# Reordered Winograd operand preparation and first two column pairs in the FFN up-projection

A Trainium2 kernel in Tile, reviewed for correctness before it was run.

## The reference

~~~python
import math
import jax, jax.numpy as jnp
from jax import lax
import numpy as np
D_MODEL = 1024
BATCH = 1
SEQ = 1024
DEPTH = 1
CHUNK = 64
PLE_DIM = 256
ROPE_THETA = 10000.0
NORM_EPS = 1e-6
GLA_HEADS = 4
GLA_WIDTH = D_MODEL // 2
GLA_DK = GLA_WIDTH // 2 // GLA_HEADS
GLA_DV = GLA_WIDTH // GLA_HEADS
GLA_GATE_RANK = 16
GLA_GATE_NORM = 16.0
DIFF_HEADS = 4
DIFF_WIDTH = D_MODEL - GLA_WIDTH
DIFF_DV = DIFF_WIDTH // DIFF_HEADS
DIFF_DQK = DIFF_DV // 2
Q_BLOCK = 128
D_FF = 256 * ((8 * D_MODEL // 3 + 255) // 256)
CONV_W = 3
IN_SIZES = (GLA_HEADS * GLA_DK, GLA_HEADS * GLA_DK, GLA_WIDTH, GLA_WIDTH, GLA_GATE_RANK,
            DIFF_WIDTH, DIFF_WIDTH, DIFF_WIDTH)
IN_COLS = sum(IN_SIZES)
kernel_name = "hymba_gla_diffattn_convffn_ple"
def rms_norm(x, g):
    xf = x.astype(jnp.float32)
    y = xf * lax.rsqrt(jnp.mean(xf * xf, axis=-1, keepdims=True) + NORM_EPS)
    return (y * g.astype(jnp.float32)).astype(x.dtype)
def rope(x, pos):
    d = x.shape[-1]
    inv_freq = ROPE_THETA ** (-jnp.arange(0, d, 2, dtype=jnp.float32) / d)
    ang = pos.astype(jnp.float32)[..., None] * inv_freq
    cos, sin = jnp.cos(ang)[:, :, None, :], jnp.sin(ang)[:, :, None, :]
    xf = x.astype(jnp.float32)
    x1, x2 = xf[..., : d // 2], xf[..., d // 2:]
    return jnp.concatenate([x1 * cos - x2 * sin, x2 * cos + x1 * sin], axis=-1).astype(x.dtype)
def gla_mixer(q, k, v, g, a_low, w_a_up, b_a, norm_g):
    B, T = q.shape[:2]
    N = T // CHUNK
    H, dk, dv = GLA_HEADS, GLA_DK, GLA_DV
    qf = q.astype(jnp.float32).reshape(B, N, CHUNK, H, dk) * (dk ** -0.5)
    kf = k.astype(jnp.float32).reshape(B, N, CHUNK, H, dk)
    vf = v.astype(jnp.float32).reshape(B, N, CHUNK, H, dv)
    log_a = jax.nn.log_sigmoid((a_low @ w_a_up + b_a).astype(jnp.float32)) / GLA_GATE_NORM
    b = jnp.cumsum(log_a.reshape(B, N, CHUNK, H, dk), axis=2)
    b_last = b[:, :, -1:]
    eb, enb = jnp.exp(b), jnp.exp(-b)
    q_fwd = qf * eb
    a_fwd = jnp.einsum('bnthd,bnshd->bnhts', q_fwd, kf * enb)
    a_bwd = jnp.einsum('bnthd,bnshd->bnhts', qf * enb, kf * eb)
    tri = jnp.tril(jnp.ones((CHUNK, CHUNK), dtype=bool))
    a = jnp.where(tri, a_fwd, a_bwd)
    o_intra = jnp.einsum('bnhts,bnshv->bnthv', a, vf)
    d_state = jnp.einsum('bnshk,bnshv->bnhkv', kf * jnp.exp(b_last - b), vf)
    decay = jnp.exp(b_last[:, :, 0])
    def step(state, inp):
        dec, ds = inp
        return dec[..., None] * state + ds, state
    s0 = jnp.zeros((B, H, dk, dv), jnp.float32)
    _, s_prev = lax.scan(step, s0, (jnp.moveaxis(decay, 1, 0), jnp.moveaxis(d_state, 1, 0)))
    s_prev = jnp.moveaxis(s_prev, 0, 1)
    o_inter = jnp.einsum('bnthk,bnhkv->bnthv', q_fwd, s_prev)
    o = (o_intra + o_inter).reshape(B, T, H, dv)
    o = rms_norm(o, norm_g.reshape(H, dv)).reshape(B, T, H * dv)
    return (o * jax.nn.silu(g.astype(jnp.float32))).astype(q.dtype)
def diff_attention(q, k, v, pos, lam, lam_init, norm_g):
    B, T = q.shape[:2]
    H, dqk, dv = DIFF_HEADS, DIFF_DQK, DIFF_DV
    q = (rope(q.reshape(B, T, H * 2, dqk), pos) * (dqk ** -0.5)).reshape(B, T, H, 2, dqk)
    k = rope(k.reshape(B, T, H * 2, dqk), pos).reshape(B, T, H, 2, dqk)
    v = v.reshape(B, T, H, dv)
    outs = []
    for blk in range(T // Q_BLOCK):
        q0 = blk * Q_BLOCK
        k_end = q0 + Q_BLOCK
        s = jnp.einsum('bqhmd,bkhmd->bhmqk', q[:, q0:k_end], k[:, :k_end]).astype(jnp.float32)
        q_chunk = (q0 + jnp.arange(Q_BLOCK)) // CHUNK
        k_chunk = jnp.arange(k_end) // CHUNK
        mask = k_chunk[None, :] <= q_chunk[:, None]
        s = jnp.where(mask, s, jnp.float32(-1e30))
        pr = jax.nn.softmax(s, axis=-1)
        w = pr[:, :, 0] - lam * pr[:, :, 1]
        outs.append(jnp.einsum('bhqk,bkhd->bqhd', w.astype(v.dtype), v[:, :k_end]))
    o = jnp.concatenate(outs, axis=1)
    o = rms_norm(o, norm_g.reshape(H, dv)) * (1.0 - lam_init)
    return o.reshape(B, T, H * dv)
def conv_ffn(h, w_up, conv_w, conv_b, w_down):
    T = h.shape[1]
    u = h @ w_up
    up = jnp.pad(u, ((0, 0), (CONV_W - 1, 0), (0, 0)))
    c = conv_b + sum(up[:, j:j + T] * conv_w[j] for j in range(CONV_W))
    gate, val = jnp.split(c, 2, axis=-1)
    return (jax.nn.gelu(gate) * val) @ w_down
def setup_inputs(seed: int = 0) -> dict:
    key = jax.random.key(seed)
    ks = jax.random.split(key, 24)
    f32 = jnp.float32
    nrm = lambda k, shape, s: jax.random.normal(k, shape, f32) * s
    gain = lambda k, shape: 1.0 + 0.01 * jax.random.normal(k, shape, f32)
    x = jax.random.normal(ks[0], (BATCH, SEQ, D_MODEL), f32)
    p = jax.random.normal(ks[1], (DEPTH, BATCH, SEQ, PLE_DIM), f32)
    offsets = jax.random.randint(ks[2], (BATCH, 1), 0, 64, dtype=jnp.int32) * CHUNK
    positions = jnp.arange(SEQ, dtype=jnp.int32)[None, :] + offsets
    return {
        "x": x,
        "p": p,
        "positions": positions,
        "norm_mix": gain(ks[3], (DEPTH, D_MODEL)),
        "w_in": nrm(ks[4], (DEPTH, D_MODEL, IN_COLS), D_MODEL ** -0.5),
        "w_a_up": nrm(ks[5], (DEPTH, GLA_GATE_RANK, GLA_HEADS * GLA_DK), GLA_GATE_RANK ** -0.5),
        "b_a": nrm(ks[6], (DEPTH, GLA_HEADS * GLA_DK), 0.01),
        "gla_norm": gain(ks[7], (DEPTH, GLA_WIDTH)),
        "lam_q1": nrm(ks[8], (DEPTH, DIFF_DQK), 0.1),
        "lam_k1": nrm(ks[9], (DEPTH, DIFF_DQK), 0.1),
        "lam_q2": nrm(ks[10], (DEPTH, DIFF_DQK), 0.1),
        "lam_k2": nrm(ks[11], (DEPTH, DIFF_DQK), 0.1),
        "diff_norm": gain(ks[12], (DEPTH, DIFF_WIDTH)),
        "w_out": nrm(ks[13], (DEPTH, D_MODEL, D_MODEL), D_MODEL ** -0.5),
        "norm_ffn": gain(ks[14], (DEPTH, D_MODEL)),
        "w_up": nrm(ks[15], (DEPTH, D_MODEL, 2 * D_FF), D_MODEL ** -0.5),
        "conv_w": nrm(ks[16], (DEPTH, CONV_W, 2 * D_FF), CONV_W ** -0.5),
        "conv_b": nrm(ks[17], (DEPTH, 2 * D_FF), 0.01),
        "w_down": nrm(ks[18], (DEPTH, D_FF, D_MODEL), D_FF ** -0.5),
        "norm_ple": gain(ks[19], (DEPTH, D_MODEL)),
        "w_ple_gate": nrm(ks[20], (DEPTH, D_MODEL, D_MODEL), D_MODEL ** -0.5),
        "w_ple_proj": nrm(ks[21], (DEPTH, PLE_DIM, D_MODEL), PLE_DIM ** -0.5),
        "norm_final": gain(ks[22], (D_MODEL,)),
    }
def reference(x, p, positions, norm_mix, w_in, w_a_up, b_a, gla_norm, lam_q1, lam_k1, lam_q2, lam_k2,
              diff_norm, w_out, norm_ffn, w_up, conv_w, conv_b, w_down, norm_ple, w_ple_gate,
              w_ple_proj, norm_final):
    split_points = [int(s) for s in np.cumsum(IN_SIZES)[:-1]]
    h = x
    for i in range(DEPTH):
        u = rms_norm(h, norm_mix[i])
        z = u @ w_in[i]
        gq, gk, gv, gg, ga, dq, dk, dv = jnp.split(z, split_points, axis=-1)
        o_gla = gla_mixer(gq, gk, gv, gg, ga, w_a_up[i], b_a[i], gla_norm[i])
        lam_init = 0.8 - 0.6 * math.exp(-0.3 * i)
        lam = (jnp.exp(jnp.sum(lam_q1[i].astype(jnp.float32) * lam_k1[i].astype(jnp.float32)))
               - jnp.exp(jnp.sum(lam_q2[i].astype(jnp.float32) * lam_k2[i].astype(jnp.float32)))
               + lam_init)
        o_diff = diff_attention(dq, dk, dv, positions, lam, lam_init, diff_norm[i])
        h = h + jnp.concatenate([o_gla, o_diff], axis=-1) @ w_out[i]
        h = h + conv_ffn(rms_norm(h, norm_ffn[i]), w_up[i], conv_w[i], conv_b[i], w_down[i])
        gate = jax.nn.sigmoid(rms_norm(h, norm_ple[i]) @ w_ple_gate[i])
        h = h + gate * (p[i] @ w_ple_proj[i])
    return rms_norm(h, norm_final)
_first_inputs = setup_inputs
def setup_inputs(seed=0):
    import zlib
    import numpy as np
    out = dict(_first_inputs(seed))
    spreads = {}
    factors = {}
    for name, (base, spread) in spreads.items():
        noise = np.random.default_rng([zlib.crc32(name.encode()), seed]).standard_normal(out[name].shape)
        drawn = base * np.exp(spread * noise) if base else spread * noise
        out[name] = __import__('jax').numpy.asarray(drawn.astype(out[name].dtype))
    for name, factor in factors.items():
        out[name] = (out[name] * factor).astype(out[name].dtype)
    return out
_narrow_inputs = setup_inputs
def setup_inputs(seed=0):
    out = dict(_narrow_inputs(seed))
    wider = {'norm_mix': 5.88,
     'b_a': 12.0,
     'gla_norm': 12.0,
     'lam_k1': 12.0,
     'lam_q2': 12.0,
     'diff_norm': 12.0,
     'norm_ffn': 10.02,
     'conv_b': 10.16,
     'norm_ple': 12.0,
     'norm_final': 6.36}
    for name, times in wider.items():
        mean = out[name].mean()
        out[name] = (mean + times * (out[name] - mean)).astype(out[name].dtype)
    return out
_drawn_inputs = setup_inputs
def setup_inputs(seed=0):
    import zlib
    import numpy as np
    out = dict(_drawn_inputs(seed))
    spreads = {}
    factors = {'b_a': 3.093, 'lam_k1': 14.388, 'norm_ple': 3.348, 'lam_q2': 8.0, 'lam_k2': 5.631}
    for name, (base, spread) in spreads.items():
        noise = np.random.default_rng([zlib.crc32(name.encode()), seed]).standard_normal(out[name].shape)
        drawn = base * np.exp(spread * noise) if base else spread * noise
        out[name] = __import__('jax').numpy.asarray(drawn.astype(out[name].dtype))
    for name, factor in factors.items():
        out[name] = (out[name] * factor).astype(out[name].dtype)
    return out
~~~

## The kernel before

This version passed the check below.

Parts that the change does not touch are left out, as marked.

~~~python
import heapq
from contextlib import ExitStack
import concourse.bass as bass
import concourse.tile as tile
from concourse import mybir
from concourse.masks import make_identity
from concourse._compat import with_exitstack
F32 = mybir.dt.float32
F32R = mybir.dt.float32r
I32 = mybir.dt.int32
BF16 = mybir.dt.bfloat16
AF = mybir.ActivationFunctionType
ALU = mybir.AluOpType
AX = mybir.AxisListType
PSUM = bass.MemoryType.PSUM
P = 128
WARM = 9
FIRST = 1
GAK = 0
FILL = [10, 8, 6, 15, 12, 13, 6, 10, 12, 9, 7, 10, 10, 6, 7, 9, 11, 8]
SHARE = [1.19, 3.5999999999999996]
CV = 4
PARTS = ((0, 0, 512), (1, 0, 256), (1, 256, 512))
GLO = (0, 1)
M03 = 2
LATE = 1
EARLY = 5
PSC = 4
LASTQ = 6
WOD = 16.0
WOS = 2
SQA = 0
FILL_END = 4
ROWS = 6
PRI = [1, 2, 1, 4, 3, 2, 1, 1]
DEL = [1.5, 5.0, 4.0, 2.6]
LOW = ['wo2', 'pp', 'wpp']
T = 1024
D = 1024
KB = D // P
HALF = 512
NTB = T // P
CHUNK = 64
NCH = T // CHUNK
DFF = 2816
NJ = DFF // P
EPS = 1e-6
LAM_INIT = 0.2
R8 = 8.0 ** -0.5
NEG = -1e30
LN_EXP = "natural_log_exp_and_others"
RSQRT_SEED = 0x5F3759DF
MS_LIMIT = 2.0 ** 121
MAGIC = 12582912.0
# ... lines 55 to 58 left out
PI_SAFE = 3.1415925
HALF_PI = 1.5707963267948966
class Line:
    def __init__(self):
# ... lines 63 to 65 left out
        self.done, self.held, self.alias = {}, {}, {}
    def op(self, eng, cols, fn, prio=2, after=(), delay=0.0, key=None):
        self.n += 1
        key = key or self.n
# ... lines 70 to 111 left out
def kernel_body(ctx: ExitStack, tc: tile.TileContext, a, out, dbg=None):
# ... lines 113 to 123 left out
    cst = ctx.enter_context(tc.tile_pool(name="cst", bufs=1))
    dram = ctx.enter_context(tc.tile_pool(name="dram", bufs=1, space=bass.MemoryType.DRAM))
    wp = ctx.enter_context(tc.tile_pool(name="wp", bufs=2))
    xu = ctx.enter_context(tc.tile_pool(name="xu", bufs=16))
    sm = ctx.enter_context(tc.tile_pool(name="sm", bufs=3))
    def ctile(shape, dt=F32, name="c"):
        wcnt[0] += 1
        return wp.tile(shape, dt, name=f"{name}{wcnt[0]}", tag="c", bufs=2)
    ident = cst.tile([P, P], F32, name="ident")
    make_identity(nc, ident)
    ones_r = cst.tile([P, P], F32R, name="ones_r")
    ones_d = ones_r.bitcast(F32)
    col = cst.tile([P, 28], F32, name="col")
# ... lines 137 to 146 left out
    vec = cst.tile([P, 8 + 2 + 4 + 4 + 1 + 24], F32, name="vec")
# ... lines 148 to 150 left out
    dve.tensor_scalar(out=gffn, in0=gffn, scalar1=-0.5, scalar2=None, op0=ALU.mult)
    def after(ins):
        return tc.issue_after(ins.ins)
    def refine(y, ms, eps, tmp):
# ... lines 155 to 158 left out
    def xt(shape, dt=F32R):
        wcnt[0] += 1
        return xu.tile(shape, dt, name=f"xt{wcnt[0]}", tag="xu")
    def raw_tile(src, shape):
        t = wp.tile(shape, F32, name=f"raw{wcnt[0]}", tag="raw")
# ... lines 164 to 166 left out
    def load_w(src, shape, lo_eng=None, new=None):
        raw = raw_tile(src, shape)
        n = wcnt[0]
        if new is None:
            hi = wp.tile(shape, F32R, name=f"wh{n}", tag="w", bufs=8)
            lo = wp.tile(shape, F32R, name=f"wl{n}", tag="w", bufs=8)
# ... lines 173 to 176 left out
    qs_d = dram.tile([8, 2, 2, 32, T], F32, name="qs_d")
    ks_d = dram.tile([8, 2, 2, 32, T], F32, name="ks_d")
    dv_d = dram.tile([2, NTB, P, HALF], F32, name="dv_d")
    on_d = dram.tile([4, P, T], F32, name="on_d")
    pp_d = dram.tile([2, 4, P, 2, HALF], F32, name="pp_d")
    h1_d = dram.tile([2, 4, P, 2, HALF], F32, name="h1_d")
    h2_d = dram.tile([2, 4, P, 2, HALF], F32, name="h2_d")
    g_d = dram.tile([NJ, P, T], F32, name="g_d")
# ... lines 185 to 188 left out
    with ExitStack() as ph:
        ph.enter_context(tc.manual_schedule(engines={pe.engine, act.engine, dve.engine, pool.engine}))
        r1 = ph.enter_context(tc.tile_pool(name="r1", bufs=1, side="right"))
        pd = ph.enter_context(tc.tile_pool(name="pd", bufs=2, space=PSUM))
        pm = ph.enter_context(tc.tile_pool(name="pm", bufs=1, space=PSUM))
        pn = ph.enter_context(tc.tile_pool(name="pn", bufs=1, space=PSUM))
        line = Line()
        rstd = cst.tile([P, T], F32, name="rstd")
        cosr = r1.tile([P, T], F32, name="cosr")
        sinr = r1.tile([P, T], F32, name="sinr")
# ... lines 199 to 213 left out
        def prepare(k, delay=3.0, after=()):
# ... lines 215 to 221 left out
            def hi():
                for nm in ("wh", "wl"):
                    wcnt[0] += 1
                    hl.append(wp.tile(shape, F32R, name=f"{nm}{wcnt[0]}", tag="w", bufs=8))
# ... lines 226 to 229 left out
        def fm(k, h, evict):
# ... lines 231 to 236 left out
            ps = pd.tile([P, HALF], F32, name="psd", tag="d")
# ... lines 238 to 244 left out
        gvp = tc.alloc_tile_pool(name="gvp", bufs=1, side="right")
        with tc.tile_pool(name="st", bufs=1, side="right") as st:
            act.preload_act_table_set(LN_EXP)
            wps = pm.tile([P, HALF], F32, name="wps", tag="m")
            warm = st.tile([P, HALF], BF16, name="warm")
# ... lines 250 to 252 left out
            pb = tc.alloc_tile_pool(name="pb", bufs=4, space=PSUM)
            gv = gvp.tile([P, NTB, HALF], F32, name="gv")
            gar = st.tile([P, KB, 16], F32, name="gar")
            gaw = gvp.tile([P, KB, 32], F32R, name="gaw")
            wau = gvp.tile([96, 256], F32R, name="wau")
            war = st.tile([32, 256], F32, name="war")
            al = gvp.tile([96, T], F32R, name="al")
            acc = [st.tile([P, HALF], F32, name="acc", bufs=2) for _ in range(2)]
            gvw = []
            def chunk(h, kp, ax, aw):
                raw = st.tile([P, 2, HALF], F32, name="xraw", bufs=4)
                split_ = h == 0 and kp < FIRST
                if h == 0:
                    wraw = wp.tile([P, 2, HALF], F32, name=f"wraw{kp}", tag="raw")
                    wcnt[0] += 1
                    wh_, wl_ = (wp.tile([P, 2, HALF], F32R, name=f"{n}{wcnt[0]}", tag="w", bufs=8) for n in ("wh", "wl"))
# ... lines 269 to 294 left out
                def square():
                    sq.append(st.tile([P, 2, HALF], F32, name="sq", bufs=2))
# ... lines 297 to 319 left out
            angi = st.tile([P, T], I32, name="angi")
            sp.dma_start(angi, a["positions"].to_broadcast([P, T]))
            ang = st.tile([P, T], F32, name="ang")
# ... lines 323 to 339 left out
            lv = st.tile([P, 4, 64], F32, name="lv")
            sp.dma_start(lv, a["lam"].to_broadcast([P, 4, 64]))
            lp = st.tile([P, 2, 64], F32, name="lp")
            ls = st.tile([P, 2], F32, name="ls")
# ... lines 344 to 365 left out
            def norm(h, ms):
                rs = rstd[:, h * HALF:(h + 1) * HALF]
                tmp = st.tile([P, HALF], F32, name="ntmp", bufs=2)
# ... lines 369 to 379 left out
            def rows(h):
                line.need(("rs", h))
                rtm_ps = pn.tile([P, 4], F32, name="rtm_ps", tag="dsp")
# ... lines 383 to 390 left out
            def low_rank(h):
                line.need(("gaw",))
                ps = pd.tile([P, HALF], F32, name="psga", tag="d")
# ... lines 394 to 399 left out
                def first():
                    alr.append(st.tile([32, HALF], F32, name="alr"))
# ... lines 402 to 408 left out
            for h in range(2):
                g_ps = [pb.tile([P, HALF], F32, name=f"gps{i}", tag="gv") for i in range(4)]
# ... lines 411 to 424 left out
                ms = pm.tile([P, HALF], F32, name=f"ms{h}", tag="m")
# ... lines 426 to 442 left out
        with ExitStack() as gs:
            g = gs.enter_context(tc.tile_pool(name="g", bufs=1, side="right", reuse_waits="tile"))
            pa = gs.enter_context(tc.tile_pool(name="pa", bufs=1, space=PSUM))
            po = gs.enter_context(tc.tile_pool(name="po", bufs=2, space=PSUM))
            rmask = g.tile([P, HALF], BF16, name="rmask")
            pool.memset(rmask, 1.0)
            pool.memset(rmask.rearrange("p (c t) -> p c t", t=CHUNK)[:, :, 0:1], 0.0)
            bmask = g.tile([P, 2, P], I32, name="bmask")
# ... lines 451 to 454 left out
            zqk = {(nm, hp): g.tile([P, T], F32, name=f"{nm}{hp}") for hp in range(2) for nm in ("zk", "zq")}
            def rotary(pr, qk, k):
                dst = (qs_d, ks_d)[qk]
                for h in range(2):
                    cs = slice(h * HALF, (h + 1) * HALF)
                    t = {}
                    def new(i, t=t):
                        t[i] = r1.tile([P, HALF], F32, name=f"rt{i}", bufs=(2, 1, 1, 2)[i])
# ... lines 463 to 466 left out
                    def ev_b(ps, key, t=t, cs=cs, new=new):
# ... lines 468 to 471 left out
                        for x, i, k_ in ((0, 0, ka), (1, 3, kb_)):
                            r_ = {}
                            def hi(x=x, i=i, r_=r_):
                                if x == 0:
                                    wcnt[0] += 1
                                    t["h"] = wp.tile([P, 2, HALF], F32R, name=f"rh{wcnt[0]}", tag="c", bufs=2)
# ... lines 478 to 510 left out
            D_ = {}
            def decays(u):
# ... lines 513 to 515 left out
                def psx():
                    ps = pm.tile([P, HALF], F32, name="psx", tag="m")
# ... lines 518 to 520 left out
                    def tile_(nm, tag=None, bufs=1):
                        t[nm] = g.tile([P, HALF], F32, name=nm, tag=tag or nm, bufs=bufs)
# ... lines 523 to 525 left out
                    def expd():
                        d["dec"] = g.tile([P, 8], F32, name="dec", bufs=2)
# ... lines 528 to 558 left out
                def turned():
                    tp = pm.tile([P, 4, P], F32, name="tp", tag="m")
# ... lines 561 to 563 left out
                    def copy():
                        d["kdT"] = g.tile([P, 4, P], F32, name="kdT", bufs=2)
# ... lines 566 to 568 left out
            S = {0: None, 1: None}
            def mix(u, prev):
# ... lines 571 to 573 left out
                def scores(i):
                    ts_ = slice(i * P, (i + 1) * P)
                    qf, qb, kf, kbt = (d["t"][x] for x in ("eb", "enb", "kf", "kbt"))
                    if i == 0:
                        d["ap"] = pa.tile([P, 2, 2, 2, P], F32, name="ap")
# ... lines 579 to 584 left out
                    def fwd():
                        at[i] = g.tile([P, 2, P], F32, name="at", bufs=2)
# ... lines 587 to 593 left out
                def inner(i):
                    if i == 0:
                        o_ps.extend(po.tile([P, HALF], F32, name=f"o{e}", tag="o") for e in range(2))
# ... lines 597 to 607 left out
                def state(c):
                    i, ci = divmod(c % 8, 2)
                    ds = pn.tile([P, P], F32, name="dsp")
# ... lines 611 to 615 left out
                    def upd():
                        Sn = g.tile([P, P], F32, name="S", bufs=4)
# ... lines 618 to 624 left out
                def squared():
                    for e in range(2):
                        def sq(e=e):
                            d["sq", e] = g.tile([P, HALF], F32, name="gsq", bufs=2)
                            act.activation(d["sq", e], o_ps[e], AF.Square)
                        line.op("A", HALF, sq, 1, key=("gsq", u, e))
                def mean(e):
                    hd = 2 * hp + e
                    ms = pm.tile([P, HALF], F32, name="gms", tag="m")
# ... lines 634 to 637 left out
                    def sqr():
                        on[0] = g.tile([P, HALF], F32, name="onl" if e else "on", tag="sa" if e else "on")
# ... lines 640 to 693 left out
        yu = ctx.enter_context(tc.tile_pool(name="yu", bufs=16, reuse_waits="tile"))
        def yt(shape, dt=F32R):
            wcnt[0] += 1
            return yu.tile(shape, dt, name=f"yt{wcnt[0]}", tag="yu")
        def head_tile(hd, shape):
            return xt(shape) if hd % 2 else yt(shape)
        def stack(hd, src, parts, m):
            t = head_tile(hd, [P, T])
            if parts == (0, 1):
# ... lines 703 to 755 left out
    pd = ctx.enter_context(tc.tile_pool(name="pd2", bufs=2, space=PSUM, reuse_waits="tile"))
    pt = ctx.enter_context(tc.tile_pool(name="pt", bufs=1, space=PSUM, reuse_waits="tile"))
# ... lines 758 to 761 left out
    def proj2(h, sq_tile):
# ... lines 763 to 766 left out
        for fb in range(KB):
# ... lines 768 to 771 left out
            ps = pd.tile([P, HALF], F32, name="psw2", tag="d")
# ... lines 773 to 811 left out
    def wt(shape, dt=F32R):
        wcnt[0] += 1
        return wp.tile(shape, dt, name=f"wt{wcnt[0]}", tag="w", bufs=8)
    W = {}
    def raw_like(shape):
        wcnt[0] += 1
        return wp.tile(list(shape), F32, name=f"raw{wcnt[0]}", tag="raw")
    def raws_up(n, new=None):
        for i in range(2):
            t = (new or dtile)((P, KB, P))
            sp.dma_start(t, a["w_up"][n + i * NJ])
            W.setdefault(n, {})["raw", i] = t
    def parted(n, name, src, shape, new, prio, after, delay):
        cols = shape[1] * shape[2]
        hl = []
# ... lines 827 to 832 left out
    def two(new):
        return lambda: (new([P, KB, P]), new([P, KB, P]))
    def prep_a(n, prio=3, delay=0.0, new=None, after=()):
        parted(n, "a", lambda: W[n]["raw", 0], (P, KB, P), two(new or yt), prio, after, delay)
    def prep_b(n, prio=3, after=(), delay=0.0):
        def new():
            t = dtile((P, 2, 4, P), F32R)
            return t[:, 0], t[:, 1]
        parted(n, "b", lambda: W[n]["raw", 1][:, 4:8], (P, 4, P), new, prio, after, delay)
    def prep_cd(n, prio=3, after=(), delay=0.0, tmp=None, new=None, late=()):
        tmp = tmp or raw_like
        rg, rv = W[n]["raw", 0], W[n]["raw", 1]
        s_ = {}
        def s1():
            s_["c"] = tmp((P, KB, P))
            dve.tensor_add(s_["c"][:, 0:4], rv[:, 0:4], rv[:, 4:8])
# ... lines 849 to 860 left out
    with ExitStack() as ph:
        ap_ = ph.enter_context(tc.tile_pool(name="at1", bufs=1, side="right", reuse_waits="tile"))
        aq = ph.enter_context(tc.tile_pool(name="at2", bufs=1, side="right", reuse_waits="tile"))
        pS = ph.enter_context(tc.tile_pool(name="pS", bufs=2, space=PSUM, reuse_waits="tile"))
        po = ph.enter_context(tc.tile_pool(name="po2", bufs=1, space=PSUM, reuse_waits="tile"))
        nrow = ap_.tile([1, 2, 64], BF16, name="nrow")
# ... lines 867 to 869 left out
        pp, wpp = {}, {}
        def load_split(src, shape, new, delay, store, key, prio=4, via=None, wait=None):
            if via:
                raw = via(shape, F32)
# ... lines 874 to 883 left out
            for i, f in enumerate(two):
                mid = line.op("A", HALF, lambda f=f: do(f), prio, (wait,) if wait else (), delay + 0.5 * i)
                le, lo_ = ("G", pool) if key[0] in LOW else ("V", dve)
                line.op(le, HALF, lambda f=f: lo_.tensor_sub(f(hl[1]), f(raw), f(hl[0]).bitcast(F32)), prio, (mid,),
                        key=key if i else None)
        def diff_v_end(tb, ps):
# ... lines 890 to 897 left out
            def rest(i):
                nonlocal t
                if i == 0:
                    t = wp.tile([P, 2, HALF], F32R, name="dvt", tag="raw")
# ... lines 902 to 910 left out
        def score(w, hd, j, i, mp):
            qb = 2 * j + i
            W = (qb + 1) * P
            if mp == 0:
                w.append([sm.tile([P, 2], F32, name="ssum"), None])
# ... lines 916 to 919 left out
            s = pS.tile([P, T], F32, name="s")
# ... lines 921 to 928 left out
            nb = sm.tile([P, 1], F32, name="nb")
            p = aq.tile([P, T if mp else W], F32, name=f"p{mp}", tag="p1" if mp else f"p{W}", bufs=1)
            tw = W * 0.001
            rs = sm.tile([P, 2], F32, name="rsum") if mp else None
# ... lines 933 to 952 left out
        def turn(w, hd, j, kp):
            tp = pt.tile([P, HALF], F32, name="tp2", tag="t")
# ... lines 955 to 962 left out
            th = ap_.tile([P, HALF], F32R, name="th", bufs=2)
            tl = ap_.tile([P, HALF], F32R, name="tl", bufs=2)
# ... lines 965 to 985 left out
        def squares(hd, j, o):
            sq = ap_.tile([P, 256], F32, name="asq", tag="aon", bufs=4)
            osb = ap_.tile([P, 256], F32, name="osb", tag="aon", bufs=4)
# ... lines 989 to 992 left out
        def normed(hd, j, ms, osb, sq):
            line.need(("s", hd, j), ("o", hd, j))
            mm(ms, ones_d, sq, True, True)
            on = ap_.tile([P, 256], F32, name="aon", tag="aon", bufs=4)
            oc = slice(j * 256, (j + 1) * 256)
# ... lines 998 to 1005 left out
            for e, fn in (
# ... lines 1007 to 1016 left out
                k_ = line.op(e, 256, fn, 1, (k_,) if k_ else ())
            k_ = line.op("A", 256, lambda: act.copy(oh[:, oc], osb), PRI[4], (k_,))
            line.op("V", 256, lambda: dve.tensor_sub(ol[:, oc], osb, oh[:, oc].bitcast(F32)), 3, (k_,), key=("n", hd, j))
            issued.add((hd, j))
        def load_part(h):
            load_split(a["w_ple_proj"][h], [P, 2, HALF], yt, DEL[0], lambda hi, lo: wpp.update({h: (hi, lo)}),
                       ("wpp", h), PRI[2], yt)
            load_split(a["pT"][h], [P, 2, HALF], yt, DEL[1], lambda hi, lo: pp.update({h: (hi, lo)}), ("pp", h), PRI[2],
                       wait=("wpp", h))
        def residual(h, q):
# ... lines 1027 to 1029 left out
        def beside():
            wo = {}
            for tbs in ((0,), (1,), (2,), (3,), (4,), (5,), (6, 7)):
                line.need(*[("e", tb - 2) for tb in tbs if tb > 1])
                ps = [pd.tile([P, HALF], F32, name="pst", tag="d") for tb in tbs]
# ... lines 1035 to 1053 left out
            for h in range(2):
                r = residual(h, 0)
                for q in range(4):
                    for b in range(2):
                        fs = slice((2 * q + b) * P, (2 * q + b + 1) * P)
                        ps = pd.tile([P, HALF], F32, name="psw", tag="d")
# ... lines 1060 to 1077 left out
            for h, c in ((0, 0), (1, 0), (0, 1), (1, 1)):
                line.need(("pp", h), ("wpp", c))
                for q in (2 * c, 2 * c + 1):
                    r = wp.tile([P, 2, HALF], F32, name="ppo", tag="raw")
                    for b in range(2):
                        fs = slice((2 * (q % 2) + b) * P, (2 * (q % 2) + b + 1) * P)
                        ps = pd.tile([P, HALF], F32, name="psp", tag="d")
                        for k in range(2):
# ... lines 1086 to 1088 left out
                            if k < 1:
                                yield
                        def copy(h=h, q=q, b=b, ps=ps, r=r):
                            act.copy(r[:, b], ps)
                            if b:
                                sp.dma_start(pp_d[h, q], r)
                        line.op("A", 512, copy, PRI[6], key=("y", h, q, b))
                        yield
            raws_up(0, raw_like)
# ... lines 1098 to 1100 left out
            for _ in proj2(0, lambda q: aq.tile([P, 2, HALF], F32, name="sq3", tag=("p1024", "p1")[q % 2])):
# ... lines 1102 to 1135 left out
        om = po.tile([P, 2, 256], F32, name="oat")
        od = [[xt([P, T]) for i in range(2)]]
        load_head(1)
        run(work(FILL[0], 0))
        run(work(FILL[1], 1))
        last = None
        for n, (hd, j) in enumerate(steps):
            if n == 4:
                line.need(("e", 7))
                load_v(1, ROWS, NTB)
                od += [[xt([P, T]) for i in range(2)] for _ in range(3)]
                load_head(2)
                load_v(2)
# ... lines 1149 to 1151 left out
            if n == 12:
                for k in range(4):
                    load_split(a["w_out"][(4 + k) * P:(5 + k) * P, :], [P, D], wt, WOD + WOS * k,
                               lambda hi, lo, k=k: wo2.update({k: (hi, lo)}), ("wo2", k), 5, yt)
            parts = shares(work(FILL[n + 2], n + 2), SHARE + [1.5] * j)
            line.need(line.alias[hd, j, 0], line.alias[hd, j, 1])
# ... lines 1158 to 1179 left out
    fp = ph.enter_context(tc.tile_pool(name="fp", bufs=1, side="right", reuse_waits="tile"))
    cwt = fp.tile([P, 2 * NJ, 4], F32, name="cwt")
    sp.dma_start(cwt, a["conv"])
    dve.tensor_scalar(out=gfin, in0=gfin, scalar1=-0.5, scalar2=None, op0=ALU.mult)
    pu = tc.alloc_tile_pool(name="pu", bufs=5, space=PSUM, reuse_waits="tile")
    NP = 2
    def stile(shape=(P, T), dt=F32):
        wcnt[0] += 1
        return fp.tile(list(shape), dt, name=f"s{wcnt[0]}", tag="s", bufs=4)
    def dtile(shape=(P, T), dt=F32):
        wcnt[0] += 1
        return fp.tile(list(shape), dt, name=f"d{wcnt[0]}", tag="d", bufs=4)
    def operand(name, q, src, new, after, prio=1):
        hl = []
        U.setdefault(name, {})[q] = hl
        def hi():
            hl.extend((new([P, 2, HALF]), new([P, 2, HALF])))
            act.copy(hl[0], src())
        k_ = line.op("A", T, hi, prio, after)
        line.op("V", T, lambda: dve.tensor_sub(hl[1], src(), hl[0].bitcast(F32)), prio, (k_,), key=(name, q))
    def scaled(h, q, prio=1):
        k_ = None
        for b in range(2):
            fb = 2 * q + b
            k_ = line.op("V", HALF, lambda fb=fb: dve.scalar_tensor_tensor(
                out=hblk(h, fb), in0=hblk(h, fb), scalar=gffn[:, fb:fb + 1], in1=rstd[:, h * HALF:(h + 1) * HALF],
                op0=ALU.mult, op1=ALU.mult), prio, (("r", h),) + ((k_,) if k_ else ()), key=("x", h, q) if b else None)
    def sums():
        b11, b21, b12, b22 = hs[0][0:2], hs[0][2:4], hs[1][0:2], hs[1][2:4]
        t1 = {}
        for q in range(2):
            scaled(1, q, 0)
            def sub(q=q):
                t1[q] = xt([P, 2, HALF], F32)
                dve.tensor_sub(t1[q], b12[q], b11[q])
            line.op("V", T, sub, 0, (("x", 1, q),), key=("t1", q))
            operand("T1", q, lambda q=q: t1[q], xt, (("t1", q),))
        for q in range(2):
            scaled(1, 2 + q, 2)
            operand("B22", q, lambda q=q: b22[q], xt, (("x", 1, 2 + q),), 2)
        for q in range(2):
            line.op("V", T, lambda q=q: dve.tensor_sub(b12[q], b22[q], b12[q]), 3, (("t1", q), ("x", 1, 2 + q)), key=("t3", q))
            operand("T3", q, lambda q=q: b12[q], xt, (("t3", q), ("T1", 0), ("T1", 1)), 3)
        for q in range(2):
            line.op("V", T, lambda q=q: dve.tensor_add(b11[q], b12[q], b11[q]), 4, (("t3", q), ("B11", q)), key=("t2", q))
            operand("T2", q, lambda q=q: b11[q], xt, (("t2", q), *[(n, i) for n in ("B22", "T3") for i in range(2)]), 4)
        for q in range(2):
            line.op("V", T, lambda q=q: dve.tensor_sub(b21[q], b21[q], b11[q]), 5, (("t2", q), ("B21", q)), key=("t4", q))
        done4 = [(n, i) for n in ("t4", "T2") for i in range(2)]
        for q in range(2):
            operand("T4", q, lambda q=q: b21[q], yt, (*done4, *((("T4", 0), ("P3", 0), ("P7", 0)) if q else ())), 5)
    PRODUCTS = {"P1": ("a", 0, "B11"), "P2": ("a", 4, "B21"), "P3": ("d", 4, "B22"), "P4": ("b", 0, "T4"),
                "P5": ("c", 0, "T1"), "P6": ("c", 4, "T2"), "P7": ("d", 0, "T3")}
    last_read = []
    def bank(key):
# ... lines 1235 to 1237 left out
        return pu.tile([P, HALF], F32, name="psu", tag="u")
    def product(n, name, ps, more=False):
        w, c, u = PRODUCTS[name]
        line.need(("w", w, n))
# ... lines 1242 to 1250 left out
    S = {}
    def first_tile(n):
        S[n, 0] = stile()
    def evict1(n, x):
        def copy():
            first_tile(n)
            act.copy(S[n, 0][:, HALF:T], x)
        line.op("A", HALF, copy, 0, ((("cv", n - 2),) if n > 1 else ()) + ((("cg", n - 2),) if n > 1 else ()), key=("s1", n))
    def evict_c11(n, x):
        line.op("A", HALF, lambda: act.copy(S[n, 0][:, 0:HALF], x), 0, (("s1", n),), key=("C11", n))
    def add_to(n, i, lo, ps, key, after, src=None):
        def fn():
            if (n, i) not in S:
                S[n, i] = stile()
            o = S[n, i][:, lo:lo + HALF]
            j, l = src or (i, lo)
            dve.tensor_add(o, S[n, j][:, l:l + HALF], ps)
        line.op("V", HALF, fn, 0, after, key=key)
    def conv(n):
        c_ = {}
        last = 4 if n == NJ - 1 else 0
        def taps(i, name, after):
            blk = n + i * NJ
            def first():
                c_[i] = ctile([P, T])
                act.activation(c_[i], S[n, i], AF.Identity, scale=cwt[:, blk, 2:3], bias=cwt[:, blk, 3:4])
            k_ = line.op("A", T, first, 1 + last, after + ((("mul", n - 1),) if n else ()))
            for d in (1, 2):
                k_ = line.op("V", T * 1.05, lambda d=d: dve.scalar_tensor_tensor(
                    out=c_[i][:, d:T], in0=S[n, i][:, 0:T - d], scalar=cwt[:, blk, 2 - d:3 - d], in1=c_[i][:, d:T],
                    op0=ALU.mult, op1=ALU.add), 2 + last, (k_,), key=(name, n) if d == 2 else None)
        taps(1, "cv", (("C21", n), ("C22", n)))
        taps(0, "cg", (("C11", n), ("C12", n), ("U2", n)))
        k_ = line.op("A", T, lambda: act.activation(c_[0], c_[0], AF.Gelu_apprx_tanh), 1 + last, (("cg", n),))
        def mul():
            dve.tensor_mul(c_[0], c_[0], c_[1])
            sp.dma_start(g_d[n], c_[0])
        line.op("V", T, mul, 2 + last, (k_, ("cv", n)), key=("mul", n))
    def first_pairs():
        ns, x, z, w, y = (0, 1), {}, {}, {}, {}
        for n in ns:
            x[n] = bank(("C11", n))
            product(n, "P1", x[n])
            evict1(n, x[n])
        squares_sum()
        for n in ns:
            line.need(("s1", n))
            product(n, "P2", x[n], True)
            evict_c11(n, x[n])
        for n in ns:
            z[n] = bank(("C12", n))
            product(n, "P5", z[n])
            def keep(n=n):
                S[n, 1] = stile()
                act.copy(S[n, 1][:, HALF:T], z[n])
            line.op("A", HALF, keep, 0, key=("s5", n))
        for n in ns:
            line.need(("s5", n))
            product(n, "P3", z[n], True)
        for n in ns:
            w[n] = bank(("C21", n))
            product(n, "P7", w[n])
# ... lines 1313 to 1315 left out
        for n in ns:
            y[n] = pd.tile([P, HALF], F32, name="psu", tag="d")
            product(n, "P6", y[n])
            add_to(n, 0, HALF, y[n], ("U2", n), (("s1", n),))
            def c22(n=n):
                o = S[n, 1][:, HALF:T]
                dve.tensor_add(o, o, S[n, 0][:, HALF:T])
            line.op("V", HALF, c22, 0, (("U2", n), ("s5", n)), key=("c22", n))
            add_to(n, 1, HALF, w[n], ("C22", n), (("c22", n),))
        for n in ns:
            line.need(("C22", n))
            product(n, "P4", w[n], True)
            add_to(n, 1, 0, w[n], ("C21", n), (("U2", n),), (0, HALF))
            add_to(n, 0, HALF, z[n], ("C12", n), (("C21", n),))
            conv(n)
    class Pair:
        def __init__(self, n):
            self.n = n
        def copied(self, i, lo, ps, key, after=()):
            n = self.n
            def fn():
                if (n, i) not in S:
                    S[n, i] = stile()
                act.copy(S[n, i][:, lo:lo + HALF], ps)
            line.op("A", HALF, fn, 0, after, key=(key, n))
        def added(self, i, lo, ps, key, after):
            n = self.n
            def fn():
                o = S[n, i][:, lo:lo + HALF]
                dve.tensor_add(o, o, ps)
            line.op("V", HALF, fn, 0, after, key=(key, n))
        def p1(self):
            n = self.n
            self.y = bank(("C21", n))
            product(n, "P1", self.y)
            self.copied(0, 0, self.y, "s1", (("cv", n - 2), ("cg", n - 2)))
        def p5(self):
            self.z = bank(("C12", self.n))
            product(self.n, "P5", self.z)
        def p6(self):
            n = self.n
            line.need(("s1", n))
            product(n, "P6", self.y, True)
            self.copied(0, HALF, self.y, "U2", (("s1", n),))
        def p2(self):
            n = self.n
            x = bank(("C11", n))
            product(n, "P2", x)
            self.added(0, 0, x, "C11", (("s1", n),))
        def p7(self):
            n = self.n
            line.need(("U2", n))
            product(n, "P7", self.y, True)
            self.copied(1, HALF, self.y, "U3", (("U2", n),))
        def c22(self):
            self.added(1, HALF, self.z, "C22", (("U3", self.n),))
        def p4(self):
            n = self.n
            line.need(("U3", n))
            product(n, "P4", self.y, True)
            self.copied(1, 0, self.y, "C21", (("U3", n),))
        def p3(self):
            n = self.n
            line.need(("C22", n))
            product(n, "P3", self.z, True)
            self.added(0, HALF, self.z, "C12", (("U2", n),))
            conv(n)
    G = {}
    def load_j(j, new_g, new_w, raw_g, delay):
# ... lines 1385 to 1388 left out
        for key, raw, new in (("dw", rw, new_w), ("dg", rg, new_g)):
            hl = []
            G[key, j] = hl
            def hi(hl=hl, raw=raw, new=new):
                hl.extend((new([P, T], F32R), new([P, T], F32R)))
                act.copy(hl[0], raw)
            k_ = line.op("A", T, hi, 3, delay=delay)
            line.op("V", T, lambda hl=hl, raw=raw: dve.tensor_sub(hl[1], raw, hl[0].bitcast(F32)), 3, (k_,), key=(key, j))
# ... lines 1397 to 1403 left out
    def down_add(h, fb, ps, key):
        line.op("V", HALF, lambda: dve.tensor_add(hblk(h, fb), hblk(h, fb), ps), 0, key=key)
    def down_group(js, first=False, then=None):
        jobs = [(h, fb) for h in range(2) for fb in range(KB)]
        if first:
            group, jobs = jobs[:5], jobs[5:]
            ps = {}
            for x in group:
                nb[0] += 1
                ps[x] = bank(("down", nb[0]))
            for j in js:
                for x in group:
# ... lines 1416 to 1418 left out
        for i, (h, fb) in enumerate(jobs):
            nb[0] += 1
            ps = bank(("down", nb[0]))
            for j in js:
                down_mm(ps, j, h, fb, j == js[0], j == js[-1])
# ... lines 1424 to 1428 left out
    for c, _ in groups:
        js.append(list(range(j0, j0 + c)))
        j0 += c
    low = lambda shape: xt(shape)
    def low_w(k):
        return wt if k < 4 else xt
    def load_group(i, raw_g, gap, part=slice(None)):
        kind = groups[i][1]
        for k, j in list(enumerate(js[i]))[part]:
            if kind == 0:
                load_j(j, xt, low_w(k), raw_g, gap * k)
            elif kind == 1:
                load_j(j, yt, yt if k == 0 else dtile, raw_g, gap * k)
            else:
                load_j(j, xt, xt if kind == 2 else wt, raw_g, gap * k)
    def squares_sum():
        line.need(("sq", 1, 2))
        ms = pt.tile([P, HALF], F32, name="ms3", tag="t")
        mm(ms, ones_d, sqs[1, 2][:, 0], True, False)
        line.need(("sq", 1, 3))
        for b in range(2):
            mm(ms, ones_d, sqs[1, 3][:, b], False, b == 1)
        line.step(2.6)
        rooted(("r", 1), ms, rstd[:, HALF:T], lambda: stile()[:, 0:HALF])
        sums()
    prep_cd(0, 3, tmp=dtile, new=yt)
    prep_a(0, 3, new=xt)
    raws_up(1)
    prep_b(0, 4, (("w", "d", 0),))
    for n, _ in enumerate(proj2(1, lambda q: stile((P, 2, HALF)))):
        if n == 6:
            line.need(("sq", 0, 3))
            ms = pt.tile([P, HALF], F32, name="ms3", tag="t")
            mm(ms, ones_d, sqs[0, 3][:, 0], True, True)
            line.step(0.86)
            rooted(("r", 0), ms, rstd[:, 0:HALF], lambda: stile()[:, 0:HALF])
            for q in range(4):
                scaled(0, q)
                operand(("B11", "B21")[q // 2], q % 2, lambda q=q: hs[0][q], yt, (("x", 0, q),), 2)
            prep_a(1, 4, 4.0, xt)
            prep_cd(1, 5, (("w", "b", 0), ("w", "a", 0)), late=(("wo2",),))
            prep_b(1, 6, (("w", "b", 0),))
    line.mark(("wo2",), line.now)
    first_pairs()
    prep_b(2, 3)
    pairs = {n: Pair(n) for n in range(2, NJ)}
    for n in range(2, NJ):
        p = pairs[n]
        p.p1()
        if n == 2:
            p.p2()
        else:
            pairs[n - 1].p3()
        p.p6()
        if n + 1 < NJ:
            raws_up(n + 1)
# ... lines 1485 to 1488 left out
        if n == 2:
            p.p5()
            p.p7()
        else:
            p.p2()
            p.p7()
            p.p5()
        p.c22()
        if n + 1 < NJ:
            prep_b(n + 1, 3, (), 3.0)
        p.p4()
    p.p3()
    load_group(0, dtile, 2.0, slice(2, None))
    for h in range(2):
        hs[h] = [yt([P, 2, HALF], F32) for _ in range(4)]
        for q in range(4):
            sp.dma_start(hs[h][q], h2_d[h, q])
    sgen = lambda: stile()
    down_group(js[0], True, lambda: load_group(1, sgen, 8.0))
    down_group(js[1], then=lambda: load_group(2, sgen, 6.0))
    down_group(js[2], then=lambda: load_group(3, sgen, 8.0))
# ... lines 1510 to 1513 left out
    pg = ph.enter_context(tc.tile_pool(name="pg", bufs=5, space=PSUM, reuse_waits="tile"))
# ... lines 1515 to 1519 left out
    def gate_split(fb, delay=0.0):
        lo_eng = "G" if fb in GLO else "V"
        def do():
            if fb in (2, 3):
                hl = [dtile((P, KB, P), F32R) for _ in range(2)]
            elif fb in (4, 5):
                hl = [xt([P, KB, P]) for i in range(2)]
            else:
                wcnt[0] += 1
                hl = [wp.tile([P, KB, P], F32R, name=f"wg{wcnt[0]}_{i}", tag="w", bufs=8) for i in range(2)]
            wg[fb] = hl
            act.copy(hl[0], raws[fb])
        k_ = line.op("A", T, do, 3, delay=delay)
        line.op(lo_eng, T, lambda: (pool if lo_eng == "G" else dve).tensor_sub(wg[fb][1], raws[fb], wg[fb][0].bitcast(F32)),
                3, (k_,), key=("gw", fb))
    nd = [0]
    def down_block(h, fb, gs, then=None):
# ... lines 1537 to 1542 left out
        ps = pg.tile([P, HALF], F32, name="psg", tag="g") if early else pd.tile([P, HALF], F32, name="psf", tag="d")
# ... lines 1544 to 1550 left out
    def last_down(h, fb):
        def then(k_):
            if fb % 2 == 0:
                vv[h].append(tuple((xt if h else yt)([P, 2, HALF]) for _ in range(2)))
            hi, lo = (x[:, fb % 2] for x in vv[h][-1])
            k1 = line.op("A", HALF, lambda: act.activation(hi, hblk(h, fb), AF.Copy, scale=gple[:, fb:fb + 1]), 1, (k_,))
# ... lines 1557 to 1572 left out
    def mean(h):
        line.need(("sq", h, 3))
        st = norm[h]
        st["ms"] = pt.tile([P, HALF], F32, name="ms3", tag="t")
# ... lines 1577 to 1597 left out
    def gate(h, c0, c1, fb, st):
        W = c1 - c0
# ... lines 1600 to 1606 left out
        psg = pg.tile([P, HALF], F32, name="psg", tag="g")[:, 0:W]
# ... lines 1608 to 1614 left out
    def added(h, c0, c1, fb, st, psg, gkey):
        W = c1 - c0
# ... lines 1617 to 1649 left out
    def mean2(h, c0, c1, st):
        st["ms"] = pt.tile([P, HALF], F32, name="ms4", tag="t")[:, 0:c1 - c0]
# ... lines 1652 to 1661 left out
    def finish(h, c0, c1, st):
        W = c1 - c0
# ... lines 1664 to 1743 left out
INV_FREQ = [1.0, 0.7498942017555237, 0.5623413324356079, 0.4216965138912201,
# ... lines 1745 to 1751 left out
def layout(i):
# ... lines 1753 to 1770 left out
    inv = np.tile(np.array(INV_FREQ, np.float32), 4)[:, None]
# ... lines 1772 to 1793 left out
def kernel(**inputs):
# ... lines 1795 to 1798 left out
    for name, arr in layout(inputs).items():
        arrays[f"in_{name}"] = arr
        aps[name] = nc.dram_tensor(f"in_{name}", arr.shape, mybir.dt.from_np(arr.dtype), kind="ExternalInput").ap()
    out = nc.dram_tensor("out_0", (2, 4, P, 2, HALF), F32, kind="ExternalOutput").ap()
# ... lines 1803 to 1807 left out
~~~

## The change

The first two column pairs of the up-projection now use the same seven-product sequence as the later pairs, through `Pair`, so partial sums stay in PSUM and the separate copies of the old opening go away. The operands are prepared in the order in which the products consume them: T1, T2, T3, B22, T4. So that the new order fits the two 16-slot pools, the low halves of B22 move to `yu` and the second half of T4 moves to `xu`.

~~~diff
--- before.py
+++ after.py
@@ -1188,13 +1188,13 @@
         return fp.tile(list(shape), dt, name=f"s{wcnt[0]}", tag="s", bufs=4)
     def dtile(shape=(P, T), dt=F32):
         wcnt[0] += 1
         return fp.tile(list(shape), dt, name=f"d{wcnt[0]}", tag="d", bufs=4)
-    def operand(name, q, src, new, after, prio=1):
+    def operand(name, q, src, new, after, prio=1, low_y=False):
         hl = []
         U.setdefault(name, {})[q] = hl
         def hi():
-            hl.extend((new([P, 2, HALF]), new([P, 2, HALF])))
+            hl.extend((new([P, 2, HALF]), (yt if low_y else new)([P, 2, HALF])))
             act.copy(hl[0], src())
         k_ = line.op("A", T, hi, prio, after)
         line.op("V", T, lambda: dve.tensor_sub(hl[1], src(), hl[0].bitcast(F32)), prio, (k_,), key=(name, q))
     def scaled(h, q, prio=1):
@@ -1215,20 +1215,20 @@
             line.op("V", T, sub, 0, (("x", 1, q),), key=("t1", q))
             operand("T1", q, lambda q=q: t1[q], xt, (("t1", q),))
         for q in range(2):
             scaled(1, 2 + q, 2)
-            operand("B22", q, lambda q=q: b22[q], xt, (("x", 1, 2 + q),), 2)
+            line.op("V", T, lambda q=q: dve.tensor_sub(b12[q], b22[q], b12[q]), 2, (("t1", q), ("x", 1, 2 + q)), key=("t3", q))
+            line.op("V", T, lambda q=q: dve.tensor_add(b11[q], b12[q], b11[q]), 2, (("t3", q), ("B11", q)), key=("t2", q))
+            operand("T2", q, lambda q=q: b11[q], xt, (("t2", q), ("T1", 0), ("T1", 1)), 2)
         for q in range(2):
-            line.op("V", T, lambda q=q: dve.tensor_sub(b12[q], b22[q], b12[q]), 3, (("t1", q), ("x", 1, 2 + q)), key=("t3", q))
-            operand("T3", q, lambda q=q: b12[q], xt, (("t3", q), ("T1", 0), ("T1", 1)), 3)
+            operand("T3", q, lambda q=q: b12[q], xt, (("t3", q), ("T2", 0), ("T2", 1)), 3)
         for q in range(2):
-            line.op("V", T, lambda q=q: dve.tensor_add(b11[q], b12[q], b11[q]), 4, (("t3", q), ("B11", q)), key=("t2", q))
-            operand("T2", q, lambda q=q: b11[q], xt, (("t2", q), *[(n, i) for n in ("B22", "T3") for i in range(2)]), 4)
+            operand("B22", q, lambda q=q: b22[q], xt, (("t3", q), ("T3", 0), ("T3", 1)), 3, True)
         for q in range(2):
             line.op("V", T, lambda q=q: dve.tensor_sub(b21[q], b21[q], b11[q]), 5, (("t2", q), ("B21", q)), key=("t4", q))
-        done4 = [(n, i) for n in ("t4", "T2") for i in range(2)]
+        done4 = [(n, i) for n in ("t4", "B22") for i in range(2)]
         for q in range(2):
-            operand("T4", q, lambda q=q: b21[q], yt, (*done4, *((("T4", 0), ("P3", 0), ("P7", 0)) if q else ())), 5)
+            operand("T4", q, lambda q=q: b21[q], xt if q else yt, (*done4, *((("T4", 0),) if q else ())), 5)
     PRODUCTS = {"P1": ("a", 0, "B11"), "P2": ("a", 4, "B21"), "P3": ("d", 4, "B22"), "P4": ("b", 0, "T4"),
                 "P5": ("c", 0, "T1"), "P6": ("c", 4, "T2"), "P7": ("d", 0, "T3")}
     last_read = []
     def bank(key):
@@ -1286,49 +1286,30 @@
             dve.tensor_mul(c_[0], c_[0], c_[1])
             sp.dma_start(g_d[n], c_[0])
         line.op("V", T, mul, 2 + last, (k_, ("cv", n)), key=("mul", n))
     def first_pairs():
-        ns, x, z, w, y = (0, 1), {}, {}, {}, {}
-        for n in ns:
-            x[n] = bank(("C11", n))
-            product(n, "P1", x[n])
-            evict1(n, x[n])
+        ps = [Pair(n) for n in range(2)]
+        for p in ps:
+            p.p1()
         squares_sum()
-        for n in ns:
-            line.need(("s1", n))
-            product(n, "P2", x[n], True)
-            evict_c11(n, x[n])
-        for n in ns:
-            z[n] = bank(("C12", n))
-            product(n, "P5", z[n])
-            def keep(n=n):
-                S[n, 1] = stile()
-                act.copy(S[n, 1][:, HALF:T], z[n])
-            line.op("A", HALF, keep, 0, key=("s5", n))
-        for n in ns:
-            line.need(("s5", n))
-            product(n, "P3", z[n], True)
-        for n in ns:
-            w[n] = bank(("C21", n))
-            product(n, "P7", w[n])
+        for p in ps:
+            x = pd.tile([P, HALF], F32, name="psu", tag="d")
+            product(p.n, "P2", x)
+            p.added(0, 0, x, "C11", (("s1", p.n),))
+        for p in ps:
+            p.p5()
+        for p in ps:
+            p.p6()
+        for p in ps:
+            p.p7()
+            p.c22()
         raws_up(2)
         prep_a(2, 4, 4.0)
         prep_cd(2, 4, (), 4.0)
-        for n in ns:
-            y[n] = pd.tile([P, HALF], F32, name="psu", tag="d")
-            product(n, "P6", y[n])
-            add_to(n, 0, HALF, y[n], ("U2", n), (("s1", n),))
-            def c22(n=n):
-                o = S[n, 1][:, HALF:T]
-                dve.tensor_add(o, o, S[n, 0][:, HALF:T])
-            line.op("V", HALF, c22, 0, (("U2", n), ("s5", n)), key=("c22", n))
-            add_to(n, 1, HALF, w[n], ("C22", n), (("c22", n),))
-        for n in ns:
-            line.need(("C22", n))
-            product(n, "P4", w[n], True)
-            add_to(n, 1, 0, w[n], ("C21", n), (("U2", n),), (0, HALF))
-            add_to(n, 0, HALF, z[n], ("C12", n), (("C21", n),))
-            conv(n)
+        for p in ps:
+            p.p3()
+        for p in ps:
+            p.p4()
     class Pair:
         def __init__(self, n):
             self.n = n
         def copied(self, i, lo, ps, key, after=()):
@@ -1347,9 +1328,9 @@
         def p1(self):
             n = self.n
             self.y = bank(("C21", n))
             product(n, "P1", self.y)
-            self.copied(0, 0, self.y, "s1", (("cv", n - 2), ("cg", n - 2)))
+            self.copied(0, 0, self.y, "s1", (("cv", n - 2), ("cg", n - 2)) if n > 1 else ())
         def p5(self):
             self.z = bank(("C12", self.n))
             product(self.n, "P5", self.z)
         def p6(self):
~~~

## The check

The check is the build for the chip, then a run in the instruction-level simulator with its race detector on. The run must end, and the outputs must be finite and agree with the reference within bounds. The ways it can end:

A. it passes
B. a data race: two accesses to the same memory (SBUF, PSUM or DRAM) that nothing orders, a PSUM bank conflict among them
C. a semaphore race: a wait that different increments can meet, or an increment or clear that is not ordered with a wait and can change what the wait sees
D. deadlock or hang: instructions wait on each other for ever, whether the build finds the cycle, the simulator stops, or the run times out
E. NaN or inf turns up in an output or on the way
F. wrong values: finite, but they differ from the reference by more than the check allows
G. a read of memory that was never written or still holds another tile's data, or an access out of bounds
H. the build refuses the kernel: no space, an operand or instruction that the hardware rules do not allow, or a check of the builder such as low-precision accumulation
I. the chip stops the program with an error

## The review, before the run

The riskiest area is slot reuse in `xu` and `yu`, because ACT and DVE follow the emitted order and a slot wait can close a cycle. Some allocation lines are not shown. The old `after` lists imply that `hs[1]` sits in `xu`, that `hs[0]` sits in `yu`, and that c0 and d0 (`prep_cd(0, ..., new=yt)`) sit in `yu`.

**`xu`, 16 slots.**
- After `proj2(1)` it holds `hs[1]` 4, a0 2 and a1 2, so 8.
- t1 (2) and T1 (4) make 14. T2 waits for `("T1", 0), ("T1", 1)`, which frees t1, and its 4 tiles make 16.
- T3 needs 4. They come from a0 and a1, which P1 and P2 of both pairs read last. Those products are on PE ahead of anything that needs T3.
- B22's two high tiles come after both T3 operands, which free `b12`.
- The two T4 tiles for q=1 come after both B22 operands, which free `b22`.
- The end state is T1 4, T2 4, T3 4, B22 high 2 and T4 2, exactly 16.

**`yu`, 16 slots.**
- It starts with `hs[0]` 4, B11 4, B21 4, c0 2 and d0 2.
- B22's low tiles (DVE, priority 3) do not wait for `t4` (DVE, priority 5), which is what frees `b11`. If B22's subtract were emitted first, `b11` could not serve it.
- c0's two slots still open after P6 of pair 0. That product needs T2 and earlier work only, and T2 precedes T3, which precedes B22.
- One cycle remains conceivable: c1 preparation (priority 5), needed by P5 of pair 1, emitted on DVE after B22's subtract. c1 is ready from the `("wo2",)` mark, with the P1 and square-sum windows before the T chain. DVE also has gaps while ACT makes T3 and B22 high parts. This is the place that deserves the least trust.
- T4 q=0 takes the remaining two of `b11` and c0. `prep_a(2, 4, 4.0)` then has `b21` or d0. Even if it goes ahead of T4, T4 waits only for P3 of pair 0, whose U3, C22 and B22 precede it.
- The steady state is 12 plus two pairs of `a` weights, which is 16.

**In-place sums.** `t3` waits for `t1`. `t2` waits for `t3` and B11. `t4` waits for `t2` and B21. B22 is read from an unmodified `b22`. T2 = B22 − B12 + B11 still holds.

**PSUM.** `y` and `z` of the two pairs take 4 of the 5 `pu` banks. P2 uses the two `pd` buffers. Their earlier tiles are evicted before `squares_sum` passes `line.need(("sq", 1, 3))`. Pair 2 takes the fifth bank, and by then the earlier last reads C21 and C12 are registered.

**Accumulation.** `y` runs P1, P6, P7, P4 and `z` runs P5, P3. Each step follows a `need` on the copy or add that read the previous sum. This is the arithmetic that pairs 2 to 21 already use, so rounding is no worse.

**Forward reference.** `p3` calls `conv(n)` before `p4` registers `("C21", n)`. If an unknown key counted as done, the first tap would read an unwritten half of `S[n, 1]`. The code treats unknown keys as pending: `late=(("wo2",),)` is registered before its mark, and the new `if n > 1 else ()` avoids keys that never arrive. No `need` between `p3` and `p4` asks for a conv result.

**`s` tag, 4 slots.** The order is S00, S10, the root temporary, S01, S11. The temporary is dead before U3, since U3 follows T2 and T3. Pair 2 waits for `cv` and `cg` of pair 0.

**Conv tiles.** The two `c` buffers hold one conv. The next waits for `("mul", n - 1)`.

**`d` and `w` tags.** b0 and b1 are still freed by P4, which stays last. `prep_cd(2)` uses the four `w` slots that c1 and d1 do not hold.

**Tail.** `xu` is released no later than before. `yu` loses two slots until the last P3, and the `hs` reload comes after it.

Chances: A 86, B 1, C 1, D 7, E 1, F 1, G 2, H 1, I 0.

Forecast: A.

## The result

The version passed the check.

## An earlier try

An earlier version of this change deadlocked:

~~~text
DeadlockException: Deadlock detected!
Tile xt252_5384 (needed by I-5392, InstTensorTensor from kernel.py::1199) is waiting for a slot of tag 'xu' of pool 'xu' (bufs=16); all of that tag's slots are held by xt200_5009, xt237_5291, xt238_5292, xt239_5295, xt240_5296, xt241_5332, xt242_5333, xt243_5336, xt244_5337, xt245_5348, xt246_5349, xt247_5357, xt248_5358, xt249_5372, xt250_5373, xt251_5383.
If the tiles on a line above must be live at the same time, raise bufs= for their tag or give some of them another tag.
  line 1784, in kernel: with tile.TileContext(nc) as tc:
~~~

From that version to this one:

~~~diff
--- before.py
+++ after.py
@@ -1183,23 +1183,23 @@
     dve.tensor_scalar(out=gfin, in0=gfin, scalar1=-0.5, scalar2=None, op0=ALU.mult)
     pu = tc.alloc_tile_pool(name="pu", bufs=5, space=PSUM, reuse_waits="tile")
     NP = 2
     def stile(shape=(P, T), dt=F32):
         wcnt[0] += 1
         return fp.tile(list(shape), dt, name=f"s{wcnt[0]}", tag="s", bufs=4)
     def dtile(shape=(P, T), dt=F32):
         wcnt[0] += 1
         return fp.tile(list(shape), dt, name=f"d{wcnt[0]}", tag="d", bufs=4)
-    def operand(name, q, src, new, after, prio=1):
+    def operand(name, q, src, new, after, prio=1, low_y=False):
         hl = []
         U.setdefault(name, {})[q] = hl
         def hi():
-            hl.extend((new([P, 2, HALF]), new([P, 2, HALF])))
+            hl.extend((new([P, 2, HALF]), (yt if low_y else new)([P, 2, HALF])))
             act.copy(hl[0], src())
         k_ = line.op("A", T, hi, prio, after)
         line.op("V", T, lambda: dve.tensor_sub(hl[1], src(), hl[0].bitcast(F32)), prio, (k_,), key=(name, q))
     def scaled(h, q, prio=1):
         k_ = None
         for b in range(2):
             fb = 2 * q + b
             k_ = line.op("V", HALF, lambda fb=fb: dve.scalar_tensor_tensor(
                 out=hblk(h, fb), in0=hblk(h, fb), scalar=gffn[:, fb:fb + 1], in1=rstd[:, h * HALF:(h + 1) * HALF],
@@ -1216,24 +1216,24 @@
             operand("T1", q, lambda q=q: t1[q], xt, (("t1", q),))
         for q in range(2):
             scaled(1, 2 + q, 2)
             line.op("V", T, lambda q=q: dve.tensor_sub(b12[q], b22[q], b12[q]), 2, (("t1", q), ("x", 1, 2 + q)), key=("t3", q))
             line.op("V", T, lambda q=q: dve.tensor_add(b11[q], b12[q], b11[q]), 2, (("t3", q), ("B11", q)), key=("t2", q))
             operand("T2", q, lambda q=q: b11[q], xt, (("t2", q), ("T1", 0), ("T1", 1)), 2)
         for q in range(2):
             operand("T3", q, lambda q=q: b12[q], xt, (("t3", q), ("T2", 0), ("T2", 1)), 3)
         for q in range(2):
-            operand("B22", q, lambda q=q: b22[q], xt, (("t3", q), ("T3", 0), ("T3", 1)), 3)
+            operand("B22", q, lambda q=q: b22[q], xt, (("t3", q), ("T3", 0), ("T3", 1)), 3, True)
         for q in range(2):
             line.op("V", T, lambda q=q: dve.tensor_sub(b21[q], b21[q], b11[q]), 5, (("t2", q), ("B21", q)), key=("t4", q))
         done4 = [(n, i) for n in ("t4", "B22") for i in range(2)]
         for q in range(2):
-            operand("T4", q, lambda q=q: b21[q], yt, (*done4, *((("T4", 0), ("P3", 0), ("P7", 0)) if q else ())), 5)
+            operand("T4", q, lambda q=q: b21[q], xt if q else yt, (*done4, *((("T4", 0),) if q else ())), 5)
     PRODUCTS = {"P1": ("a", 0, "B11"), "P2": ("a", 4, "B21"), "P3": ("d", 4, "B22"), "P4": ("b", 0, "T4"),
                 "P5": ("c", 0, "T1"), "P6": ("c", 4, "T2"), "P7": ("d", 0, "T3")}
     last_read = []
     def bank(key):
         if len(last_read) >= 5:
             line.need(last_read[-5])
         last_read.append(key)
         return pu.tile([P, HALF], F32, name="psu", tag="u")
     def product(n, name, ps, more=False):
~~~

## Which parts matter

Each of these was run through the same check:

- the change without its part at lines 1196 to 1196 (from `hl.extend((new([P, 2, HALF]), new([P, 2, HALF])))`) of the kernel before: deadlocked ("DeadlockException: Deadlock detected! / Tile xt252_5384 (needed by I-5392, InstTensorTensor from kernel.py::1199) is waiting for a slot of tag 'xu' of pool 'xu' (bufs=16); all of that tag's slots are held by xt200_5009, xt237_5291, xt238_5292, xt239_5295, xt240_5296, xt241_5332, xt242_5333, xt243_5336, xt244_5337, xt245_5348, xt246_5349, xt247_5357, xt248_5358, xt249_5372, xt250_5373, xt251_5383. / If the tiles on a line above must be live at the same time, raise bufs= for their tag or give some of them another tag.")
- the change without its part at lines 1219 to 1230 (from `operand("B22", q, lambda q=q: b22[q], xt, (("x", 1, 2 + q),), 2)`) of the kernel before: passed the check

## Why

**The runs that failed did so in pool `xu`.**
- In the new operand order, with every operand tile of B22 in `xu`, the build deadlocks. The earlier try and the run without the part at line 1196 print the same message.
- The waiter is `xt252_5384`, needed by an instruction from line 1199. That line is the `dve.tensor_sub(hl[1], src(), ...)` in `operand`, so the waiter is a low half.
- The `after` lists put T2 behind T1, T3 behind T2 and B22 behind T3. The numbers 237 to 252 run without a gap and fall into eight adjacent pairs, one pair per `operand` call. Counted out, 237–240 are T1, 241–244 T2, 245–248 T3, 249/250 B22 q=0, and 251/252 B22 q=1.
- In code order, `act.copy(hl[0], src())` takes `xt251`, and the subtract then needs `xt252`. Fifteen of the sixteen holders are operand tiles that products of every pair through n=21 still read. P3 of those pairs needs B22 itself, so none of the fifteen can be freed first.
- The sixteenth holder is the lone older tile `xt200`. It fits `b22[1]`, the source that the waiting subtract itself reads. Freeing it needs the subtract, and the subtract needs the slot. The line that allocates `hs[1]` is left out, so this identity is inferred.

**What the passing version counts.** `(yt if low_y else new)([P, 2, HALF])` moves both B22 low halves to `yu`. At the second B22 operand, `xu` then holds 12 tiles of T1 to T3, two B22 high halves and `b22[1]`, which is 15. Once `b22[1]` is free, the two T4 q=1 tiles (`xt if q else yt`) bring it to 16. The slip that breaks it is dropping `low_y`, and that was run.

**Why the old order needs no such move.** Without the part at lines 1219 to 1230, the version passed. There the operands are made as T1, B22, T3, T2, all in `xu`, and T4 goes to `yu`. That also makes 16 operand tiles. The last one made in `xu` is T2, whose source `b11` belongs to `hs[0]`, which the review's reading places in `yu`. No source then takes a seventeenth `xu` slot. The run also shows that the new `first_pairs` does not depend on the new operand order to be right.

**In-place sums.** `t3` overwrites `b12` after `("t1", q)`, and `t2` overwrites `b11` after `("t3", q), ("B11", q)`. `t4` waits for `("t2", q), ("B21", q)`. The keys `("B11", q)` and `("B21", q)` order each overwrite after the split of the old value; neither was dropped in a run.

**PSUM banks.** The two pairs hold two `y` and two `z` tiles of the five in `pu`, and P2 uses the two `pd` tiles. Pair 2's P1 takes the fifth bank. Its P2 finds five entries, so `line.need(last_read[-5])` waits for `("C21", 0)`, which `p4` registers.

**Partial sums.** On `y`, each further product follows a `need` on the copy of the sum before it: `s1`, then `U2`, then `U3`. On `z`, P3 follows `("C22", n)`. Later pairs already used this arithmetic.

**Forward key.** In `first_pairs`, `p3` calls `conv(n)` before `p4` registers `("C21", n)`. The pass shows that the tap did not read the unwritten half of `S[n, 1]`. The rule that holds it back is in lines of `Line` that are left out.

**Not settled.** The exact fit of `yu`, and whether `if n > 1 else ()` in `p1` is needed, were not run on their own. T4 q=1 was not run alone in `yu` with `low_y` in place.

## On a chip

The two opening pairs read partial sums out of PSUM between products of one accumulation, as the old opening also did, and the Trainium skill, PSUM — Partial Sum Buffer, says the hardware allows such a read when it is synchronised. Whether the new order is faster on a chip rests on nothing shown.

## The review in hindsight

The forecast was right, and the deciding step was the `xu` count that ends "exactly 16", with B22's low halves in `yu`. Its T3 step also stands: the deadlock list holds all four T3 tiles by the review's reading of the order, so the slots did come free.

Its B22 step stands too. It gives the two high tiles the slots that `b12` frees, and places T4 "after both B22 operands, which free `b22`", so `b22[1]` is still held inside the second B22 operand. The review puts no figure on that moment. It is 15 with `low_y` and 17 without it, and it explains why the move to `yu` exists. `operand` shows it: the subtract reads `src()` while it takes the slot of `hl[1]`.

The least trust went to a `yu` cycle between c1 and B22's subtract. That cycle was not closed by a line, and it did not occur. The runs that deadlocked did so in `xu`. The forward reference to `("C21", n)` was spotted and judged correctly.

## What to carry to other kernels

When operands are split into high and low tiles in a pool with a fixed slot count, count the peak inside each split and not only the final set. If the source lives in the same pool, it still holds a slot while the low half asks for one. A reorder that keeps the final total at the slot count can still deadlock when the last operand made takes its source from that pool, so compare which pool the last source is in before and after the change.
